# A change to a kernel

A Trainium2 kernel in Tile for eight cores. Each change is traced through the code before it is run; then its result is given, and at the end why.

## The inputs

From the reference program:

~~~python
D_MODEL = 2048
BATCH = 1
SEQ = 256
DEPTH = 1
CHUNK = 64
WINDOW = 128
WINDOW_CHUNKS = WINDOW // CHUNK
ATTN_WIDTH = D_MODEL // 2
ATTN_HEAD_DIM = 64
ATTN_HEADS = ATTN_WIDTH // ATTN_HEAD_DIM
ATTN_KV_HEADS = max(1, ATTN_HEADS // 8)
ATTN_KV_WIDTH = ATTN_KV_HEADS * ATTN_HEAD_DIM
RET_WIDTH = D_MODEL - ATTN_WIDTH
RET_HEADS = 4
RET_HEAD_DIM = RET_WIDTH // RET_HEADS
D_MIX = ATTN_WIDTH + RET_WIDTH
D_FF = ((8 * D_MODEL // 3 + 255) // 256) * 256
ROPE_BASE = 10000.0
EPS = 1e-6
IN_SPLITS = (ATTN_WIDTH, ATTN_KV_WIDTH, ATTN_KV_WIDTH, RET_WIDTH, RET_WIDTH, RET_WIDTH, RET_WIDTH)
D_IN = sum(IN_SPLITS)
kernel_name = 'hybrid_swa_sink_retention_macaron'
_drawn_inputs = setup_float32
def setup_float32(seed: int = 0) -> dict:
    key = jax.random.key(0)
    ks = jax.random.split(key, 16)
    def normal(k, shape, scale):
        return jax.random.normal(k, shape, jnp.float32) * scale
    return {
        'x': normal(ks[0], (BATCH, SEQ, D_MODEL), 1.0),
        'norm_ffn1_w': 1.0 + normal(ks[1], (DEPTH, D_MODEL), 0.02),
        'ffn1_w_gate': normal(ks[2], (DEPTH, D_MODEL, D_FF), D_MODEL ** -0.5),
        'ffn1_w_up': normal(ks[3], (DEPTH, D_MODEL, D_FF), D_MODEL ** -0.5),
        'ffn1_w_down': normal(ks[4], (DEPTH, D_FF, D_MODEL), D_FF ** -0.5),
        'norm_mix_w': 1.0 + normal(ks[5], (DEPTH, D_MODEL), 0.02),
        'w_in': normal(ks[6], (DEPTH, D_MODEL, D_IN), D_MODEL ** -0.5),
        'attn_sinks': normal(ks[7], (DEPTH, ATTN_HEADS), 1.0),
        'ret_gn_w': 1.0 + normal(ks[8], (DEPTH, RET_WIDTH), 0.02),
        'w_out': normal(ks[9], (DEPTH, D_MIX, D_MODEL), D_MIX ** -0.5),
        'norm_ffn2_w': 1.0 + normal(ks[10], (DEPTH, D_MODEL), 0.02),
        'ffn2_w_gate': normal(ks[11], (DEPTH, D_MODEL, D_FF), D_MODEL ** -0.5),
        'ffn2_w_up': normal(ks[12], (DEPTH, D_MODEL, D_FF), D_MODEL ** -0.5),
        'ffn2_w_down': normal(ks[13], (DEPTH, D_FF, D_MODEL), D_FF ** -0.5),
        'norm_final_w': 1.0 + normal(ks[14], (D_MODEL,), 0.02),
    }
def setup_float32(seed=0):
    import zlib
    import numpy as np
    out = dict(_drawn_inputs(seed))
    spreads = {}
    factors = {'norm_ffn1_w': 5.322,
     'norm_mix_w': 3.399,
     'attn_sinks': 171.817,
     'ret_gn_w': 64.432,
     'norm_ffn2_w': 32.869,
     'norm_final_w': 21.64}
    for name, (base, spread) in spreads.items():
        noise = np.random.default_rng([zlib.crc32(name.encode()), seed]).standard_normal(out[name].shape)
        drawn = base * np.exp(spread * noise) if base else spread * noise
        out[name] = __import__('jax').numpy.asarray(drawn.astype(out[name].dtype))
    for name, factor in factors.items():
        out[name] = (out[name] * factor).astype(out[name].dtype)
    return out
def setup_inputs():
    return {k: jnp.asarray(v).astype(jnp.bfloat16) for k, v in setup_float32(0).items()}
~~~

## The kernel

This version passes the check below. Parts that the changes do not touch are left out, as marked.

~~~python
import numpy as np
import ml_dtypes
import concourse.bass as bass
import concourse.tile as tile
from concourse import mybir
from contextlib import ExitStack
BF = mybir.dt.bfloat16
F32 = mybir.dt.float32
ACTF = mybir.ActivationFunctionType
ALU = mybir.AluOpType
AX = mybir.AxisListType
ET = mybir.EngineType
GRP = [list(range(8))]
D = 2048
KT = 16
EPS = 1e-6
def input_shard_spec():
    c8 = ("core_a", "core_b", "hbm")
    return {
        "ffn1_w_gate": (None, None, c8),
        "ffn1_w_up": (None, None, c8),
        "ffn1_w_down": (None, c8, None),
        "ffn2_w_gate": (None, None, c8),
        "ffn2_w_up": (None, None, c8),
        "ffn2_w_down": (None, c8, None),
    }
# ... lines 27 to 54 left out
def kernel(tc, ins, outs):
# ... lines 56 to 60 left out
    small_d = nc.inline_tensor(small_np, name="small_tab")
    pid = nc.partition_id()
    with ExitStack() as es:
        cst = es.enter_context(tc.tile_pool(name="cst", bufs=1))
        wp = es.enter_context(tc.tile_pool(name="wp", bufs=1))
        act = es.enter_context(tc.tile_pool(name="act", bufs=1))
        wk = es.enter_context(tc.tile_pool(name="wk", bufs=3))
        ps = es.enter_context(tc.tile_pool(name="ps", bufs=1, space=bass.MemoryType.PSUM))
        NB = {"gu": 5, "dn": 2, "ex": 1}
        def bank(tag, dtype=F32, shape=(128, 512), name=None):
            return ps.tile(list(shape), dtype, name=name or tag, tag=tag, bufs=NB[tag])
        es.enter_context(tc.manual_schedule(engines={ET.PE, ET.DVE, ET.Activation, ET.Pool, ET.SP}))
        paced = []
        def wload(out, in_, pace=0, after=None):
            i = nc.sync.dma_start(out=out, in_=in_)
            if after is None and pace and len(paced) >= pace:
                after = paced[-pace]
            if after is not None:
                tc.add_manual_dep(i.ins, after.ins.name,
                                  mybir.DependencyInfo(mybir.DependencyClass.Sync, mybir.DependencyReason.DATA),
                                  reason="bounded weight queue")
            paced.append(i)
            return i
        x = ins["x"][0]
        small = cst.tile([128, 448], BF, name="small")
        xin = [wk.tile([128, D], BF, name=f"xin{h}", tag="big4", bufs=5) for h in range(2)]
        nw3s = {0: cst.tile([16, 128], BF, name="nw3"), 16: cst.tile([32, 128], BF, name="nw2")}
        nc.sync.dma_start(out=xin[0][:, 0:1024], in_=x[0:128, 0:1024])
        nc.scalar.dma_start(out=small[:], in_=small_d[:, :])
        nc.scalar.dma_start(out=nw3s[0][:], in_=ins["norm_ffn1_w"].rearrange("o (k p) -> (o k) p", p=128))
        nc.sync.dma_start(out=xin[0][:, 1024:2048], in_=x[0:128, 1024:2048])
        ident = small[:, 0:128]
        sel = small[:, 128:192].rearrange("p (a c) -> p a c", a=2)
        e8 = [small[0:8, 192:320], small[0:8, 320:448]]
        def gu_weights(pref, pace, hook=None):
            g = ins[pref + "_w_gate"][0].rearrange("(k p) c -> p k c", p=128)
            u = ins[pref + "_w_up"][0].rearrange("(k p) c -> p k c", p=128)
            slabs = []
            for s in range(8):
                t = wp.tile([128, 2, 2, 704], BF, name=f"wgu{s}", tag=f"wgu{s}")
                p = pace + 1 if pace and s >= 4 else pace
                wload(t[:, :, 0, :], g[:, 2 * s:2 * s + 2, :], p)
                wload(t[:, :, 1, :], u[:, 2 * s:2 * s + 2, :], p)
                slabs.append(t)
                if hook is not None:
                    hook(s)
            return slabs
        def dn_weights(pref, pace):
            dn = ins[pref + "_w_down"][0]
            wd = []
            wdt = wp.tile([128, 2, 512], BF, name="wdt", tag="wdt")
            for q in range(4):
                t = wp.tile([128, 5, 512], BF, name=f"wd{q}", tag=f"wd{q}")
                src = dn[0:640, q * 512:(q + 1) * 512].rearrange("(t p) c -> p t c", p=128)
                if pace:
                    wload(t[:, 0:3, :], src[:, 0:3, :], pace)
                    wload(t[:, 3:5, :], src[:, 3:5, :], pace)
                else:
                    wload(t[:], src, pace)
                wd.append(t)
                if q == 0:
                    for b in range(2):
                        wload(wdt[b * 64:b * 64 + 64, :, :], dn[640:704, :].rearrange("p (a b c) -> p a b c", b=2, c=512)[:, :, b, :], pace)
            return wd, wdt
        def hook1(s):
            if s == 0:
                for c in (0, 1024):
                    nc.sync.dma_start(out=xin[1][:, c:c + 1024], in_=x[128:256, c:c + 1024])
            if s == 1:
                for j, nm in enumerate(("norm_mix_w", "norm_ffn2_w")):
                    nc.sync.dma_start(out=nw3s[16][j * 16:16 + j * 16, :], in_=ins[nm].rearrange("o (k p) -> (o k) p", p=128))
        S1 = gu_weights("ffn1", 0, hook1)
        samep = cst.tile([128, 528], F32, name="samep")
        nc.sync.dma_start(out=samep[:], in_=samep_d[:, :])
        identf, sel16 = samep[:, 384:512], samep[:, 512:528]
        nws = cst.tile([8, 256], BF, name="nws")
        nc.sync.dma_start(out=nws[:], in_=ins["norm_final_w"].rearrange("(g c) -> g c", c=256))
        hd = pid // 2
        kv = pid // 4
        wd1, wdt1 = dn_weights("ffn1", 0)
        trig = cst.tile([128, 2, 256], F32, name="trig")
        nc.sync.dma_start(out=trig[:], in_=trig_d[:, :].rearrange("p (a s) -> p a s", a=2))
        dec = cst.tile([128, 2, 128], F32, name="dec")
        nc.sync.dma_start(out=dec[:], in_=dec_d[bass.ds(hd, 1), :, :].rearrange("o p (a s) -> (o p) a s", a=2))
        gnw = cst.tile([128, 128], BF, name="gnw")
        nc.sync.dma_start(out=gnw[:], in_=ins["ret_gn_w"][0, bass.ds(pid * 128, 128)].partition_broadcast(128))
        snk = cst.tile([128, 2], BF, name="snk")
        nc.sync.dma_start(out=snk[:], in_=ins["attn_sinks"][0, bass.ds(pid * 2, 2)].partition_broadcast(128))
        xo = [cst.tile([128, 256], BF, name=f"xo{h}") for h in range(2)]
        for h in range(2):
            nc.sync.dma_start(out=xo[h][:], in_=x[bass.ds(pid * 16 + h * 128, 16), :].rearrange("p (g c) -> g p c", c=256))
        win = wp.tile([128, KT, 832], BF, name="win")
        wi = ins["w_in"][0].rearrange("(k p) c -> p k c", p=128)
        segs = [(128, 1280 + (pid % 2) * 1024 + hd * 256, 256), (512, 3328 + pid * 128, 128),
                (0, pid * 128, 128), (384, 1024 + kv * 64, 64), (640, 1152 + kv * 64, 64),
                (704, 4352 + pid * 128, 128)]
        for lo, src, n in segs:
            step = 4 if n > 64 else 8
            for kk in range(0, KT, step):
                wload(win[:, kk:kk + step, lo:lo + n], wi[:, kk:kk + step, bass.ds(src, n)], 4)
        wout = wp.tile([128, 2, D], BF, name="wout")
        for j in range(2):
            for c in range(0, D, 1024):
                wload(wout[:, j, c:c + 1024], ins["w_out"][0, bass.ds(pid * 128 + j * 1024, 128), c:c + 1024], 3)
        g2 = ins["ffn2_w_gate"][0].rearrange("(k p) c -> p k c", p=128)
        u2 = ins["ffn2_w_up"][0].rearrange("(k p) c -> p k c", p=128)
        S2 = []
        def load2(s, a, after=None):
            if a == 0:
                S2.append(wp.tile([128, 2, 2, 704], BF, name=f"wgu{s}", tag=f"wgu{s}"))
            wload(S2[s][:, :, a, :], (g2, u2)[a][:, 2 * s:2 * s + 2, :], 3, after)
        for i in range(2):
            load2(i // 2, i % 2)
        zer = cst.tile([128, 128], BF, name="zer")
        nc.vector.memset(zer[:], 0.0)
        ones = cst.tile([128, 128], F32, name="ones")
        nc.vector.memset(ones[:], 1.0)
        eighth = cst.tile([128, 128], F32, name="eighth")
        nc.vector.memset(eighth[:], 0.125)
        mhalf = cst.tile([128, 16], F32, name="mhalf")
        nc.vector.memset(mhalf[:], -0.5)
        onesb = cst.tile([128, 128], BF, name="onesb")
        nc.gpsimd.memset(onesb[:], 1.0)
        qind = cst.tile([128, 128], BF, name="qind")
        kmask = cst.tile([128, 128], BF, name="kmask")
        nc.gpsimd.memset(qind[:], 0.0)
        nc.gpsimd.memset(kmask[:], 0.0)
        nc.gpsimd.memset(qind[:, 0:64], 1.0)
        nc.gpsimd.memset(kmask[:, 64:128], -1e30)
        selq = cst.tile([128, 8, 128], BF, name="selq")
        nc.gpsimd.memset(selq[:], 0.0)
        for g in range(8):
            nc.gpsimd.tensor_copy(selq[:, g, g::8], small[:, 128:144])
        def rsqrt(out, v):
            nc.gpsimd.tensor_tensor(out=out, in0=v, in1=mhalf[:, 0:v.shape[1]], op=ALU.pow)
        rs_buf = [act.tile([128, D], BF, name=f"rs{h}") for h in range(2)]
        ag_buf = [act.tile([128, 8, 16, KT], BF, name=f"ag{h}") for h in range(2)]
        st_buf = [act.tile([128, 8, 6], F32, name=f"st{h}") for h in range(2)]
        rb_buf = [act.tile([128, 8, 16], F32, name=f"rb{h}") for h in range(2)]
        qk_buf = [act.tile([128, 8, 256], BF, name=f"qk{h}") for h in range(2)]
        rf_buf = act.tile([128, 8], F32, name="rf")
        shared = [t[:] for t in rs_buf + ag_buf + st_buf + rb_buf + qk_buf + [rf_buf]]
        cc = es.enter_context(tc.collective(replica_groups=GRP, shared_outs=shared, sems=30))
        sems = list(cc.sems)
        def gather(dst, src, pattern, kind):
            sem = sems.pop()
            n = cc.remote_dma_broadcast_einops(dst, src, remote_sem=sem, **{kind: pattern})
            cc.wait_inc(sem, n, acquire=[dst])
        mm = nc.tensor.matmul
        aw = cst.tile([128, 1], F32, name="aw")
        nc.scalar.activation(aw[:], mhalf[:, 0:1], ACTF.Square)
        warm = bank("ex")
        for i in range(18):
            mm(warm[:, 0:128], lhsT=zer[:], rhs=zer[:], start=True, stop=True)
        w1t = cst.tile([128, 16], F32, name="w1t")
        w2t = cst.tile([128, 32], F32, name="w2t")
        def norm_cols(dst, a, b, tag="ex"):
            pnw = bank(tag, BF, (128, b - a), "pnw")
            nc.tensor.transpose(pnw[:], nw3s[a][:], ident[0:b - a, 0:b - a])
            nc.vector.tensor_copy(dst[:], pnw[:])
        warm = bank("ex")
        hT1 = [wk.tile([128, KT, 128], BF, name=f"hT1{h}", tag="big4", bufs=5) for h in range(2)]
        rbc = [cst.tile([128, 128], F32, name=f"rbc{h}") for h in range(2)]
        ssq = cst.tile([128, 2], F32, name="ssq1")
        def xpose_t(h, k4, tag):
            pt = bank(tag, BF, (128, 4, 128), "pt")
            for j in range(4):
                k = k4 * 4 + j
                nc.tensor.transpose(pt[:, j, :], xin[h][:, k * 128:(k + 1) * 128], ident)
            return pt
        def xpose_e(h, k4, pt):
            if k4 != 2:
                nc.vector.tensor_tensor(out=hT1[h][:, k4 * 4:k4 * 4 + 4, :], in0=pt[:],
                                        in1=w1t[:, k4 * 4:k4 * 4 + 4].unsqueeze(2).to_broadcast([128, 4, 128]), op=ALU.mult)
            else:
                for j in range(4):
                    k = k4 * 4 + j
                    nc.scalar.activation(hT1[h][:, k, :], pt[:, j, :], ACTF.Copy, scale=w1t[:, k:k + 1])
        def rms1_sq(h):
            junk = wk.tile([128, D], BF, name="junk", tag="big4", bufs=5)
            nc.scalar.activation(junk[:], xin[h][:], ACTF.Square, accum_out=ssq[:, h:h + 1])
        def rms1(h):
            v = wk.tile([128, 1], F32, name="v1")
            nc.vector.tensor_scalar(v[:], ssq[:, h:h + 1], 1.0 / D, EPS, ALU.mult, ALU.add)
            r = wk.tile([128, 1], F32, name="r1")
            rsqrt(r[:], v[:])
            dg = wk.tile([128, 128], F32, name="dg", tag="dg", bufs=2)
            nc.vector.tensor_scalar_mul(dg[:], ident, r[:])
            return dg
        def rms1_mm(h, dg):
            pr = bank("ex")
            mm(pr[:, 0:128], lhsT=ones[:], rhs=dg[:], start=True, stop=True)
            nc.scalar.copy(rbc[h][:], pr[:, 0:128])
        nwb = cst.tile([128, 2, 256], F32, name="nwb")
        def norm_w():
            pw = bank("ex")
            for j in range(2):
                mm(pw[:, j * 256:j * 256 + 256], lhsT=e8[j], rhs=nws[:], start=True, stop=True)
            nc.scalar.copy(nwb[:].rearrange("p j c -> p (j c)"), pw[:])
        def tail_copy(slabs, wgt, s):
            nc.vector.tensor_copy(wgt[:, 2 * s:2 * s + 2, :].rearrange("p k (a c) -> p k a c", a=2), slabs[s][:, :, :, 640:704])
        def pair_mm(pt, slabs, rhs, b, k, st, sp):
            t = slabs[k // 2]
            n = 2 if b < 2 else 1
            for j in range(n):
                c = (2 * b + j) * 128
                for gu in range(2):
                    o = (2 * j + gu) * 128
                    mm(pt[:, o:o + 128], lhsT=t[:, k % 2, gu, c:c + 128], rhs=rhs(k),
                       start=st and j == 0 and gu == 0, stop=sp and j == n - 1 and gu == 1)
        def tail_mm(pt, wgt, rhs, k, sp):
            mm(pt[:, 256:384], lhsT=wgt[:, k, :], rhs=rhs(k), start=False, stop=sp)
        def ev_scale(pt, b, rb):
            w = 512 if b < 2 else 384
            sc = wk.tile([128, 4, 128], F32, name="sc", tag="m1", bufs=3)
            nc.vector.tensor_tensor(out=sc[:, 0:w // 128, :], in0=pt[:, 0:w].rearrange("p (a t) -> p a t", t=128),
                                    in1=rb[:].unsqueeze(1).to_broadcast([128, w // 128, 128]), op=ALU.mult)
            return sc[:].rearrange("p a t -> p (a t)")
        def ev_silu(src, b):
            n = 2 if b < 2 else 1
            sg = wk.tile([128, 2, 128], F32, name="sg", tag="sg", bufs=3)
            v = src[:, 0:n * 256].rearrange("p (j g t) -> p j g t", g=2, t=128)
            nc.scalar.activation(sg[:, 0:n, :], v[:, :, 0, :], ACTF.Silu)
            r = [sg, v, None, None]
            if b == 2:
                s5 = wk.tile([64, 128], F32, name="s5", tag="s5", bufs=1)
                u5 = wk.tile([64, 128], F32, name="u5", tag="u5", bufs=1)
                nc.scalar.activation(s5[:], src[0:64, 256:384], ACTF.Silu)
                nc.scalar.copy(u5[:], src[64:128, 256:384])
                r[2:] = [s5, u5]
            return r
        def ev_mul(hid, b, r):
            n = 2 if b < 2 else 1
            sg, v, s5, u5 = r
            nc.vector.tensor_tensor(out=hid[:, 2 * b:2 * b + n, :], in0=sg[:, 0:n, :], in1=v[:, :, 1, :], op=ALU.mult)
            if b == 2:
                nc.vector.tensor_tensor(out=hid[0:64, 5, :], in0=s5[:], in1=u5[:], op=ALU.mult)
                nc.vector.tensor_tensor(out=hid[64:128, 5, :], in0=s5[:], in1=u5[:], op=ALU.mult)
        def gu_evac(pts, hid, bs, rb):
            pend = []
            for pt, b in zip(pts, bs):
                src = ev_scale(pt, b, rb) if rb is not None else pt[:]
                pend.append((b, ev_silu(src, b)))
                if len(pend) > 1:
                    ev_mul(hid, *pend.pop(0))
            for t in pend:
                ev_mul(hid, *t)
        class Down:
            def __init__(self, hid, wd, wdt, tags=("dn", "dn")):
                self.hid, self.wd, self.wdt, self.tags = hid, wd, wdt, tags
                self.send = wk.tile([128, D], BF, name="send", tag="big4", bufs=5)
                self.p = {}
            def main(self, q, t0, t1):
                if t0 == 0:
                    self.p[q] = bank(self.tags[q // 2])
                for t in range(t0, t1):
                    mm(self.p[q][:], lhsT=self.hid[:, t, :], rhs=self.wd[q][:, t, :], start=t == 0, stop=False)
            def tails(self, pair):
                for b in range(2):
                    q = pair * 2 + b
                    mm(self.p[q][:], lhsT=self.hid[b * 64:b * 64 + 64, 5, :], rhs=self.wdt[b * 64:b * 64 + 64, pair, :], start=False, stop=True)
                for b in range(2):
                    q = pair * 2 + b
                    o = self.send[:, q * 512:(q + 1) * 512]
                    if b == 0:
                        nc.vector.tensor_copy(o, self.p[q][:])
                    else:
                        nc.scalar.copy(o, self.p[q][:])
            def last_main(self, q):
                b = q % 2
                p = [bank(t) for t in ("ex", "dn")] if b else [bank("gu"), bank("gu")]
                for t in range(5):
                    for a in range(2):
                        mm(p[a][:, 0:256], lhsT=self.hid[:, t, :], rhs=self.wd[q][:, t, a * 256:a * 256 + 256], start=t == 0, stop=False)
                for a in range(2):
                    mm(p[a][:, 0:256], lhsT=self.hid[b * 64:b * 64 + 64, 5, :], rhs=self.wdt[b * 64:b * 64 + 64, 1, a * 256:a * 256 + 256], start=False, stop=True)
                o = q * 512
                nc.vector.tensor_copy(self.send[:, o:o + 256], p[0][:, 0:256])
                nc.scalar.copy(self.send[:, o + 256:o + 512], p[1][:, 0:256])
            def pair(self, pair):
                for b in range(2):
                    self.main(pair * 2 + b, 0, 5)
                self.tails(pair)
        xres = [xo[0], xo[1]]
        class Exch:
            def __init__(self, l, h, scale):
                self.l, self.h, self.scale = l, h, scale
                self.tag = "ex" if l == 0 and h == 0 else "dn"
            def send(self, snd, part, n=1024):
                a = part * n
                gather(rs_buf[self.h][:, a:a + n], snd[:, a:a + n], "R (S p) f -> S (R p) f", "rearrange")
            def resid_q(self):
                self.p = bank("gu")
                mm(self.p[:, 0:256], lhsT=samep[:, 256:384], rhs=xres[self.h][:], start=True, stop=False)
            def select_q(self, gs):
                for g in gs:
                    mm(self.p[:, 0:256], lhsT=selq[:, g, :], rhs=rs_buf[self.h][:, g * 256:(g + 1) * 256], start=False, stop=g == 7)
            def select(self, part):
                if part == 0:
                    self.p = bank("ex")
                for a in range(2):
                    for j in (2 * part, 2 * part + 1):
                        g = 2 * j + a
                        mm(self.p[32 * j:32 * j + 32, 0:256], lhsT=sel[:, a, :], rhs=rs_buf[self.h][:, g * 256:(g + 1) * 256],
                           start=a == 0, stop=a == 1)
                if part == 1:
                    self.resid()
            def resid(self):
                self.xn = xn = act.tile([128, 256], F32, name=f"xn{self.l}{self.h}", tag=f"xn{self.h}", bufs=2)
                nc.vector.scalar_tensor_tensor(out=xn[:], in0=self.p[:, 0:256], scalar=self.scale, in1=xres[self.h][:], op0=ALU.mult, op1=ALU.add)
                xres[self.h] = xn
                sq = wk.tile([128, 256], BF, name="sq", tag="sq", bufs=1)
                self.s = wk.tile([128, 1], F32, name="s")
                nc.scalar.activation(sq[:], xn[:], ACTF.Square, accum_out=self.s[:])
            def trans(self):
                p = bank("ex", F32, (128, 2, 128), "ptr")
                for j in range(2):
                    nc.tensor.transpose(p[:, j, :], self.xn[:, j * 128:(j + 1) * 128], identf)
                ho = wk.tile([128, 16, 8, 2], BF, name="ho", tag="ho", bufs=2)
                w = w2t[:, 16 * self.l:16 * self.l + 16].rearrange("p (g j) -> p j g", j=2)
                self.ho_i = nc.vector.tensor_tensor(out=ho[:].rearrange("p t g j -> p j g t"), in0=p[:].rearrange("p j (g t) -> p j g t", t=16),
                                                    in1=w.unsqueeze(3).to_broadcast([128, 2, 8, 16]), op=ALU.mult)
                gather(ag_buf[self.h][:].rearrange("p r t k -> p r (t k)"), ho[:].rearrange("p t g j -> p (t g j)"), "R p f -> S p R f", "repeat")
            def stats(self):
                p2 = bank(self.tag)
                mm(p2[:, 0:1], lhsT=samep[:, 0:128], rhs=self.s[:], start=True, stop=True)
                v = wk.tile([128, 1], F32, name="v")
                nc.vector.tensor_scalar(v[:], p2[:, 0:1], 1.0 / D, EPS, ALU.mult, ALU.add)
                r = wk.tile([128, 1], F32, name="r")
                rsqrt(r[:], v[:])
                self.ss = wk.tile([128, 16], F32, name="ss")
                nc.gpsimd.tensor_tensor(out=self.ss[:], in0=sel16, in1=r[:].to_broadcast([128, 16]), op=ALU.mult)
            def spread(self):
                p3 = bank(self.tag)
                mm(p3[:, 0:16], lhsT=eighth[:], rhs=self.ss[:], start=True, stop=True)
                r16 = wk.tile([128, 16], F32, name="r16")
                nc.scalar.copy(r16[:], p3[:, 0:16])
                gather(rb_buf[self.h][:], r16[:], "R p f -> S p R f", "repeat")
            def fstats(self):
                p2 = bank("ex")
                mm(p2[:, 0:1], lhsT=samep[:, self.h * 128:(self.h + 1) * 128], rhs=self.s[:], start=True, stop=True)
                v = wk.tile([128, 1], F32, name="v")
                nc.vector.tensor_scalar(v[:], p2[:, 0:1], 1.0 / D, EPS, ALU.mult, ALU.add)
                self.r = wk.tile([128, 1], F32, name="r")
                rsqrt(self.r[:], v[:])
            def finish_a(self):
                hn = wk.tile([128, 256], BF, name="hn", tag="hn", bufs=1)
                nc.vector.scalar_tensor_tensor(out=hn[:], in0=self.xn[:], scalar=self.r[:], in1=nwb[:, 0, :], op0=ALU.mult, op1=ALU.mult)
                gather(ag_buf[0][:].rearrange("p r t k -> p r (t k)"), hn[:], "R p f -> S p R f", "repeat")
            def store_a(self):
                for g in range(8):
                    nc.sync.dma_start(
                        out=outs[0][0, 0:128, g * 256:(g + 1) * 256].rearrange("(r p) c -> p r c", p=16),
                        in_=ag_buf[0][g * 16:(g + 1) * 16, :, :, :].rearrange("p r t k -> p r (t k)"))
            def finish_b(self):
                hn = wk.tile([128, 256], BF, name="hn", tag="hn", bufs=1)
                sq = wk.tile([128, 256], BF, name="sq", tag="sq", bufs=1)
                self.s = wk.tile([128, 1], F32, name="s")
                nc.vector.scalar_tensor_tensor(out=hn[:], in0=self.p[:, 0:256], scalar=0.5, in1=nwb[:, 1, :], op0=ALU.mult, op1=ALU.mult)
                nc.scalar.activation(sq[:], self.p[:, 0:256], ACTF.Square, scale=0.5, accum_out=self.s[:])
                gather(ag_buf[1][:].rearrange("p r t k -> p r (t k)"), hn[:], "R p f -> S p R f", "repeat")
                self.fstats()
                gather(rf_buf[:], self.r[:], "R p f -> S p (R f)", "repeat")
            def store_b(self):
                yo = wk.tile([128, 8, 256], BF, name="yo", tag="big4", bufs=5)
                for r in range(8):
                    src = ag_buf[1][:, r, :, :].rearrange("p t k -> p (t k)")
                    if r in (2, 5):
                        nc.scalar.activation(yo[:, r, :], src, ACTF.Copy, scale=rf_buf[:, r:r + 1])
                    else:
                        nc.vector.tensor_scalar_mul(yo[:, r, :], src, rf_buf[:, r:r + 1])
                    if r in (1, 4, 7):
                        r0 = r - 2 if r > 1 else 0
                        nc.sync.dma_start(
                            out=outs[0][0, 128 + r0 * 16:128 + (r + 1) * 16, :].rearrange("(r p) (g c) -> (p g) r c", p=16, c=256),
                            in_=yo[:, r0:r + 1, :])
        def hrhs(h):
            v = ag_buf[h][:].rearrange("p r t k -> p (r t) k")
            return lambda k: v[:, :, k]
        rhs1 = [lambda k, h=h: hT1[h][:, k, :] for h in range(2)]
        wgt1 = wp.tile([128, KT, 128], BF, name="wgt", tag="wgt")
        pts = [xpose_t(0, k4, "dn" if k4 < 2 else "gu") for k4 in range(4)]
        for i in range(8):
            mm(warm[:, 0:128], lhsT=zer[:], rhs=zer[:], start=True, stop=True)
        norm_cols(w1t, 0, 16)
        for k4 in range(4):
            xpose_e(0, k4, pts[k4])
        warm = bank("ex")
        for i in range(16):
            mm(warm[:, 0:128], lhsT=zer[:], rhs=zer[:], start=True, stop=True)
        pA = [bank("gu") for _ in range(3)]
        pB = None
        hidA = wk.tile([128, 6, 128], BF, name="hid", tag="hid", bufs=2)
        hidB = wk.tile([128, 6, 128], BF, name="hid", tag="hid", bufs=2)
        kb = 0
        def b01(k):
            for b in range(2):
                pair_mm(pB[b], S1, rhs1[1], b, k, k == 0, k == KT - 1)
        nfill = (2, 1, 2, 1, 2, 1, 1, 1)
        for s in range(8):
            if s >= 1:
                tail_copy(S1, wgt1, s - 1)
            for k in (2 * s, 2 * s + 1):
                for b in range(3):
                    pair_mm(pA[b], S1, rhs1[0], b, k, k == 0, False if b == 2 else k == KT - 1)
            if s == 0:
                for k4 in range(3):
                    xpose_e(1, k4, xpose_t(1, k4, "dn" if k4 < 2 else "ex"))
                pB = [bank("gu") for _ in range(2)]
            if s >= 1:
                for k in (2 * s - 2, 2 * s - 1):
# ... lines 472 to 497 left out
        dA = Down(hidA, wd1, wdt1)
        eA, eB = Exch(0, 0, 0.5), Exch(0, 1, 0.5)
        dA.pair(0)
        eA.send(dA.send, 0)
        pB2 = bank("gu")
        def b2(k):
            pair_mm(pB2, S1, rhs1[1], 2, k, k == 0, False)
            tail_mm(pB2, wgt1, rhs1[1], k, k == KT - 1)
# ... lines 506 to 511 left out
        gu_evac([pB2], hidB, [2], rbc[1])
        dB = Down(hidB, wd1, wdt1, ("dn", "gu"))
        dB.main(0, 0, 4)
        eA.select(0)
        dB.main(1, 0, 4)
        eA.select(1)
        dB.main(2, 0, 2)
        eA.trans()
        dB.main(2, 2, 4)
        dB.main(0, 4, 5)
        dB.main(1, 4, 5)
        dB.tails(0)
        eB.send(dB.send, 0)
        eA.stats()
        dB.main(3, 0, 4)
        dB.main(2, 4, 5)
        dB.main(3, 4, 5)
        eA.spread()
        dB.tails(1)
        eB.send(dB.send, 1)
        hm = [hrhs(0), hrhs(1)]
        rbv = [rb_buf[h][:].rearrange("p r t -> p (r t)") for h in range(2)]
        kc = act.tile([128, 256], BF, name="kc")
        vr = act.tile([128, 64], BF, name="vr")
        snk8 = cst.tile([128, 2], BF, name="snk8")
        class Mix:
            def __init__(self, h):
                self.h, self.nb = h, h + 1
            def rqk(self, j, k0=0, k1=KT):
                h = self.h
                if j == 0 and k0 == 0:
                    self.pb = bank("gu")
                c = 128 + 128 * j
                for k in range(k0, k1):
                    mm(self.pb[:, j * 128:(j + 1) * 128], lhsT=win[:, k, c:c + 128], rhs=hm[h](k), start=k == 0, stop=k == KT - 1)
            def decs(self):
                h, nb = self.h, self.nb
                self.dr = wk.tile([128, 2, 128], F32, name="dr", tag="tg", bufs=2)
                nc.vector.tensor_tensor(out=self.dr[:, 0:nb, :], in0=dec[:, 0:nb, :], in1=rbv[h].unsqueeze(1).to_broadcast([128, nb, 128]), op=ALU.mult)
            def rot_send(self):
                h = self.h
                m1 = wk.tile([128, 2, 128], F32, name="m1", tag="sg", bufs=3)
                m2 = wk.tile([128, 2, 128], F32, name="m2", tag="sg", bufs=3)
                own = wk.tile([128, 2, 128], BF, name="own", tag="own", bufs=2)
                pbv = self.pb[:, 0:256].rearrange("p (a t) -> p a t", t=128)
                cs = trig[:, 0, h * 128:(h + 1) * 128].unsqueeze(1).to_broadcast([128, 2, 128])
                sn = trig[:, 1, h * 128:(h + 1) * 128].unsqueeze(1).to_broadcast([128, 2, 128])
                nc.vector.tensor_tensor(out=m1[:], in0=pbv, in1=cs, op=ALU.mult)
                nc.vector.tensor_tensor(out=m2[:], in0=pbv, in1=sn, op=ALU.mult)
                nc.vector.tensor_tensor(out=own[:, 0, :], in0=m1[:, 0, :], in1=m2[:, 1, :], op=ALU.subtract)
                nc.vector.tensor_tensor(out=own[:, 1, :], in0=m2[:, 0, :], in1=m1[:, 1, :], op=ALU.add)
                gather(qk_buf[h][:], own[:].rearrange("p a t -> p (a t)"), "R p f -> S p R f", "repeat")
            def rot_recv(self):
                h = self.h
                self.rot = act.tile([128, 4, 128], BF, name=f"rot{h}")
                nc.vector.tensor_copy(self.rot[:].rearrange("p (r a) t -> p r (a t)", r=2), qk_buf[h][:, bass.ds(hd * 2, 2), :])
            def rcol(self):
                h = self.h
                prc = bank("dn" if h == 0 else "ex")
                mm(prc[:, 0:1], lhsT=rbv[h][0:1, :], rhs=ones[0:1, 0:1], start=True, stop=True)
                self.rc = rc = wk.tile([128, 2], F32, name="rc")
                nc.vector.tensor_copy(rc[:, 0:1], prc[:, 0:1])
                nc.vector.tensor_scalar_mul(rc[:, 1:2], prc[:, 0:1], 0.5)
            def vgr(self, k0=0, k1=KT):
                h = self.h
                if k0 == 0:
                    self.pc = bank("gu")
                for k in range(k0, k1):
                    mm(self.pc[:, 0:128], lhsT=hm[h](k), rhs=win[:, k, 512:640], start=k == 0, stop=k == KT - 1)
            def vr_evac(self):
                h = self.h
                self.vt = act.tile([128, 128], BF, name=f"vt{h}")
                nc.scalar.activation(self.vt[:], self.pc[:, 0:128], ACTF.Copy, scale=self.rc[:, 0:1])
            def vga(self):
                h = self.h
                self.pg = bank("gu")
                for k in range(KT):
                    mm(self.pg[:, 0:64], lhsT=hm[h](k), rhs=win[:, k, 640:704], start=k == 0, stop=k == KT - 1)
            def va_evac(self):
                h = self.h
                self.va = act.tile([128, 64], BF, name=f"va{h}")
                nc.scalar.activation(self.va[:], self.pg[:, 0:64], ACTF.Copy, scale=self.rc[:, 0:1])
                src = self.va[64:128, :] if h == 0 else self.va[0:64, :]
                nc.gpsimd.tensor_copy(vr[h * 64:h * 64 + 64, :], src)
            def vgg(self, k0=0, k1=KT):
                h = self.h
                for k in range(k0, k1):
                    mm(self.pg[:, 64:192], lhsT=hm[h](k), rhs=win[:, k, 704:832], start=k == 0, stop=k == KT - 1)
            def vgg_evac(self):
                h, pg, rc = self.h, self.pg, self.rc
                th = wk.tile([128, 128], F32, name="th", tag="th", bufs=1)
                nc.scalar.activation(th[:], pg[:, 64:192], ACTF.Tanh, scale=rc[:, 1:2])
                sl = wk.tile([128, 128], F32, name="sl", tag="sl", bufs=1)
                nc.vector.scalar_tensor_tensor(out=sl[:], in0=th[:], scalar=1.0, in1=pg[:, 64:192], op0=ALU.add, op1=ALU.mult)
                self.gg = act.tile([128, 128], F32, name=f"gg{h}")
                nc.vector.scalar_tensor_tensor(out=self.gg[:], in0=sl[:], scalar=rc[:, 1:2], in1=gnw[:], op0=ALU.mult, op1=ALU.mult)
            def qk0(self):
                h = self.h
                pa = self.pa = bank("gu")
                for k in range(KT):
                    mm(pa[:, 0:128], lhsT=win[:, k, 0:128], rhs=hm[h](k), start=k == 0, stop=k == KT - 1)
            def qk1(self):
                h, pa = self.h, self.pa
                for k in range(KT):
                    mm(pa[:, 128:256], lhsT=win[:, k, 384:512], rhs=hm[h](k), start=k == 0, stop=k == KT - 1)
                self.qT = act.tile([128, 128], BF, name=f"qT{h}")
                nc.vector.tensor_tensor(out=self.qT[:], in0=pa[:, 0:128], in1=rbv[h], op=ALU.mult)
                nc.vector.tensor_tensor(out=kc[:, h * 128:(h + 1) * 128], in0=pa[:, 128:256], in1=rbv[h], op=ALU.mult)
            def ret_s(self):
                h, nb = self.h, self.nb
                pS = bank("gu")
                self.blocks = [(h, 0)] if h == 0 else [(1, 0), (0, 1)]
                for i, (kh, db) in enumerate(self.blocks):
                    for j in range(2):
                        mm(pS[:, i * 128:(i + 1) * 128], lhsT=M[kh].rot[:, 2 + j, :], rhs=self.rot[:, j, :], start=j == 0, stop=j == 1)
                self.pT = act.tile([128, 2, 128], BF, name=f"pT{h}")
                for i, (kh, db) in enumerate(self.blocks):
                    nc.vector.scalar_tensor_tensor(out=self.pT[:, i, :], in0=pS[:, i * 128:(i + 1) * 128], scalar=M[kh].rc[:, 0:1],
                                                   in1=self.dr[:, db, :], op0=ALU.mult, op1=ALU.mult)
            def ret_o(self):
                h, nb = self.h, self.nb
                pR = bank("gu")
                for i, (kh, db) in enumerate(self.blocks):
                    mm(pR[:, 0:128], lhsT=self.pT[:, i, :], rhs=M[kh].vt[:], start=i == 0, stop=i == nb - 1)
                stt = act.tile([128, 6], F32, name=f"stt{h}")
                if True:
                    nc.vector.bn_stats(stt[:], pR[:, 0:128])
                    gather(st_buf[h][:], stt[:], "R p f -> S p R f", "repeat")
                self.ro = act.tile([128, 128], F32, name=f"ro{h}")
                nc.scalar.copy(self.ro[:], pR[:, 0:128])
            def logits(self):
                h = self.h
                tag = "gu" if h == 0 else "dn"
                self.pL = [bank(tag), bank(tag)]
                for hh in range(2):
                    pr = slice(hh * 64, hh * 64 + 64)
                    p1 = slice(hh * 64, hh * 64 + 1)
                    pL = self.pL[hh]
                    if h == 0:
                        mm(pL[:, 0:128], lhsT=self.qT[pr, :], rhs=kc[pr, 0:128], start=True, stop=False)
                        mm(pL[:, 0:128], lhsT=qind[p1, :], rhs=kmask[p1, :], start=False, stop=False)
                    else:
                        for c in range(2):
                            mm(pL[c * 64:c * 64 + 64, 0:128], lhsT=self.qT[pr, c * 64:c * 64 + 64], rhs=kc[pr, 64 + c * 64:192 + c * 64], start=True, stop=False)
                    mm(pL[:, 128:129], lhsT=onesb[p1, :], rhs=snk8[p1, hh:hh + 1], start=False, stop=True)
            def sm1(self):
                mx = wk.tile([128, 2], F32, name="mx")
                for hh in range(2):
                    nc.vector.tensor_reduce(out=mx[:, hh:hh + 1], in_=self.pL[hh][:, 0:129], axis=AX.X, op=ALU.max)
                nm = wk.tile([128, 2], F32, name="nm")
                nc.vector.tensor_scalar_mul(nm[:], mx[:], -0.125)
                self.pe = wk.tile([128, 2, 132], F32, name="pe", tag="pe", bufs=2)
                self.sm = wk.tile([128, 2], F32, name="sm")
                for hh in range(2):
                    nc.scalar.activation(self.pe[:, hh, 0:129], self.pL[hh][:, 0:129], ACTF.Exp, bias=nm[:, hh:hh + 1], scale=0.125, accum_out=self.sm[:, hh:hh + 1])
            def sm2(self):
                rd = wk.tile([128, 2], F32, name="rd")
                nc.vector.reciprocal(rd[:], self.sm[:])
                self.pn = wk.tile([128, 2, 128], BF, name="pn", tag="pn", bufs=2)
                for hh in range(2):
                    nc.vector.tensor_scalar_mul(self.pn[:, hh, :], self.pe[:, hh, 0:128], rd[:, hh:hh + 1])
            def att_x(self):
                pX = bank("gu", BF, (128, 2, 128), "pX")
                for hh in range(2):
                    nc.tensor.transpose(pX[:, hh, :], self.pn[:, hh, :], ident)
                self.pXs = wk.tile([128, 2, 128], BF, name="pXs", tag="pXs", bufs=2)
                nc.vector.tensor_copy(self.pXs[:], pX[:])
            def att_o(self):
                pO = bank("gu")
                for hh in range(2):
                    o = pO[hh * 64:(hh + 1) * 64, :]
                    if self.h == 0:
                        mm(o[:, 0:128], lhsT=self.va[:], rhs=self.pXs[:, hh, :], start=True, stop=True)
                    else:
                        mm(o[:, 0:64], lhsT=vr[:], rhs=self.pXs[:, hh, 0:64], start=True, stop=True)
                        mm(o[:, 64:128], lhsT=self.va[:], rhs=self.pXs[:, hh, 64:128], start=True, stop=True)
                self.ao = act.tile([128, 128], BF, name=f"ao{self.h}")
                nc.scalar.copy(self.ao[:], pO[:, 0:128])
            def gn1(self):
                h = self.h
                self.mv = mv = wk.tile([128, 2], F32, name="mv")
                nc.vector.bn_aggr(mv[:], st_buf[h][:, bass.ds(hd * 2, 2), :].rearrange("p a b -> p (a b)"))
                ve = wk.tile([128, 1], F32, name="ve")
                nc.vector.tensor_scalar(ve[:], mv[:, 1:2], EPS, None, ALU.add)
                self.rg = wk.tile([128, 1], F32, name="rg")
                rsqrt(self.rg[:], ve[:])
            def gn2(self):
                mv, rg = self.mv, self.rg
                cn = wk.tile([128, 128], F32, name="cn", tag="cn", bufs=1)
                nc.vector.tensor_scalar(cn[:], self.ro[:], mv[:, 0:1], rg[:], ALU.subtract, ALU.mult)
                self.rt = wk.tile([128, 128], BF, name="rt", tag="rt", bufs=2)
                nc.vector.tensor_tensor(out=self.rt[:], in0=cn[:], in1=self.gg[:], op=ALU.mult)
            def ret_t(self):
                pY = bank("gu", BF, (128, 128), "pY")
                nc.tensor.transpose(pY[:], self.rt[:], ident)
                self.rT = act.tile([128, 128], BF, name=f"rT{self.h}")
                nc.scalar.copy(self.rT[:], pY[:])
            def out_ao(self):
                self.po = [bank("dn"), bank("dn"), bank("gu"), bank("gu")]
                for q in range(4):
                    mm(self.po[q][:], lhsT=self.ao[:], rhs=wout[:, 0, q * 512:(q + 1) * 512], start=True, stop=False)
            def outproj(self, e):
                send = wk.tile([128, D], BF, name="send", tag="big4", bufs=5)
                p = self.po
                for q in range(4):
                    mm(p[q][:], lhsT=self.rT[:], rhs=wout[:, 1, q * 512:(q + 1) * 512], start=False, stop=True)
                    if q % 2 == 0:
                        nc.vector.tensor_copy(send[:, q * 512:(q + 1) * 512], p[q][:])
                    else:
                        self.out_i = nc.scalar.copy(send[:, q * 512:(q + 1) * 512], p[q][:])
                        e.send(send, q // 2)
        nc.vector.tensor_scalar_mul(snk8[:], snk[:], 8.0)
        M = [Mix(0), Mix(1)]
        A, B = M
        fA, fB = Exch(1, 0, 1.0), Exch(1, 1, 1.0)
        nc.scalar.activation(aw[:], mhalf[:, 0:1], ACTF.Exp)
        for kk in range(0, KT, 8):
            nc.scalar.copy(win[:, kk:kk + 8, 448:512], win[:, kk:kk + 8, 384:448])
        A.rqk(0)
        A.rqk(1)
        A.rot_send()
        eB.select(0)
        A.qk0()
        A.decs()
        A.qk1()
        A.rcol()
        eB.select(1)
        A.vgr(0, 8)
        A.logits()
        A.vgr(8, KT)
        eB.trans()
        A.vr_evac()
        A.sm1()
        A.vga()
        A.va_evac()
        A.rot_recv()
        A.ret_s()
        eB.stats()
        A.vgg(0, 8)
        A.ret_o()
        A.sm2()
        A.vgg(8, KT)
        A.vgg_evac()
        A.att_x()
        eB.spread()
        A.att_o()
        A.gn1()
        A.gn2()
        B.rqk(0)
        B.rqk(1)
        B.rot_send()
        A.ret_t()
        B.qk0()
        A.out_ao()
        A.outproj(fA)
        for i in (2, 3, 4):
            load2(i // 2, i % 2, A.out_i if i == 2 else None)
        B.rcol()
        B.decs()
        B.qk1()
        B.vgr()
        B.vr_evac()
        B.logits()
        B.sm1()
        fA.select(0)
        B.vga()
        B.va_evac()
        fA.select(1)
        B.vgg()
        fA.trans()
        B.rot_recv()
        B.sm2()
        for i in range(5, 16):
            load2(i // 2, i % 2, fA.ho_i if i == 5 else None)
        wd2, wdt2 = [], wp.tile([128, 2, 512], BF, name="wdt", tag="wdt")
        def load_wd2(q, after=None):
            dn = ins["ffn2_w_down"][0]
            t = wp.tile([128, 5, 512], BF, name=f"wd{q}", tag=f"wd{q}")
            src = dn[0:640, q * 512:(q + 1) * 512].rearrange("(t p) c -> p t c", p=128)
            wload(t[:, 0:3, :], src[:, 0:3, :], 3, after)
            wload(t[:, 3:5, :], src[:, 3:5, :], 3)
            wd2.append(t)
            if q == 0:
                for b in range(2):
                    wload(wdt2[b * 64:b * 64 + 64, :, :], dn[640:704, :].rearrange("p (a b c) -> p a b c", b=2, c=512)[:, :, b, :], 3)
        load_wd2(0)
        B.ret_s()
        fA.stats()
        B.vgg_evac()
        B.ret_o()
        B.att_x()
        fA.spread()
        B.att_o()
        B.gn1()
        B.gn2()
        B.out_ao()
        B.ret_t()
        B.outproj(fB)
        wgt2 = wp.tile([128, KT, 128], BF, name="wgt", tag="wgt")
        rhs2 = [hrhs(0), hrhs(1)]
        gA, gB = Exch(2, 0, 0.5), Exch(2, 1, 0.5)
        hid2 = [wk.tile([128, 6, 128], BF, name="hid", tag="hid", bufs=2) for _ in range(2)]
        pA = [bank("gu") for _ in range(3)]
        def select_b():
            fB.select(0)
            fB.select(1)
        def trans_b():
            fB.trans()
            for q in range(1, 4):
                load_wd2(q, fB.ho_i if q == 1 else None)
        between = {
            7: [select_b],
            9: [trans_b],
            10: [fB.stats],
            13: [fB.spread],
        }
        for k in range(KT):
            for f in between.get(k, ()):
                f()
            for b in range(3):
                pair_mm(pA[b], S2, rhs2[0], b, k, k == 0, False if b == 2 else k == KT - 1)
            if k % 2 == 1:
                tail_copy(S2, wgt2, k // 2)
            if k >= 4:
                tail_mm(pA[2], wgt2, rhs2[0], k - 4, False)
        for k in range(12, 16):
            tail_mm(pA[2], wgt2, rhs2[0], k, k == 15)
        gu_evac(pA, hid2[0], range(3), rbv[0])
        def gu_bank(h, b):
            pt = bank("gu")
            for k in range(KT):
                pair_mm(pt, S2, rhs2[h], b, k, k == 0, k == KT - 1 and b < 2)
                if b == 2:
                    tail_mm(pt, wgt2, rhs2[h], k, k == KT - 1)
            gu_evac([pt], hid2[h], [b], rbv[h])
        dA2 = Down(hid2[0], wd2, wdt2)
        gu_bank(1, 0)
        dA2.pair(0)
# ... lines 850 to 853 left out
        gA.send(dA2.send, 1)
        pB2 = bank("gu")
        for k in range(KT):
            pair_mm(pB2, S2, rhs2[1], 2, k, k == 0, False)
# ... lines 858 to 866 left out
        gA.store_a()
        dB2 = Down(hid2[1], wd2, wdt2, ("dn", "gu"))
        dB2.main(0, 0, 4)
        dB2.main(1, 0, 4)
# ... lines 871 to 884 left out
~~~

## The check

Each version is built for the chip and then run in the instruction-level simulator with its race detector on. The run must end, and the outputs must be finite and agree with the reference within bounds. A version can fail by a data race, a semaphore race, a deadlock, NaN or inf, wrong values, a read of memory that it has not written, or a refusal by the build. The simulator fills memory that was never written with NaN and refuses most reads of bytes that still belong to an earlier tile. Tile gives a tile its slot at its first write; tiles of one tag take their slots in the order in which the code first writes them, while other ready work may be reordered; a deadlock over slots is found when the kernel is built.

## Change 1, to the kernel above

~~~diff
--- before.py
+++ after.py
@@ -154,14 +154,13 @@
         segs = [(128, 1280 + (pid % 2) * 1024 + hd * 256, 256), (512, 3328 + pid * 128, 128),
                 (0, pid * 128, 128), (384, 1024 + kv * 64, 64), (640, 1152 + kv * 64, 64),
                 (704, 4352 + pid * 128, 128)]
-        for lo, src, n in segs:
+        def load_win(lo, src, n, kk, step, after=None):
+            wload(win[:, kk:kk + step, lo:lo + n], wi[:, kk:kk + step, bass.ds(src, n)], 4, after)
+        for lo, src, n in segs[:-1]:
             step = 4 if n > 64 else 8
             for kk in range(0, KT, step):
-                wload(win[:, kk:kk + step, lo:lo + n], wi[:, kk:kk + step, bass.ds(src, n)], 4)
-        wout = wp.tile([128, 2, D], BF, name="wout")
-        for j in range(2):
-            for c in range(0, D, 1024):
-                wload(wout[:, j, c:c + 1024], ins["w_out"][0, bass.ds(pid * 128 + j * 1024, 128), c:c + 1024], 3)
+                load_win(lo, src, n, kk, step)
+        load_win(*segs[-1], 0, 4)
         g2 = ins["ffn2_w_gate"][0].rearrange("(k p) c -> p k c", p=128)
         u2 = ins["ffn2_w_up"][0].rearrange("(k p) c -> p k c", p=128)
         S2 = []
@@ -169,8 +168,6 @@
             if a == 0:
                 S2.append(wp.tile([128, 2, 2, 704], BF, name=f"wgu{s}", tag=f"wgu{s}"))
             wload(S2[s][:, :, a, :], (g2, u2)[a][:, 2 * s:2 * s + 2, :], 3, after)
-        for i in range(2):
-            load2(i // 2, i % 2)
         zer = cst.tile([128, 128], BF, name="zer")
         nc.vector.memset(zer[:], 0.0)
         ones = cst.tile([128, 128], F32, name="ones")
@@ -559,7 +556,7 @@
                 nc.vector.tensor_tensor(out=m1[:], in0=pbv, in1=cs, op=ALU.mult)
                 nc.vector.tensor_tensor(out=m2[:], in0=pbv, in1=sn, op=ALU.mult)
                 nc.vector.tensor_tensor(out=own[:, 0, :], in0=m1[:, 0, :], in1=m2[:, 1, :], op=ALU.subtract)
-                nc.vector.tensor_tensor(out=own[:, 1, :], in0=m2[:, 0, :], in1=m1[:, 1, :], op=ALU.add)
+                self.own_i = nc.vector.tensor_tensor(out=own[:, 1, :], in0=m2[:, 0, :], in1=m1[:, 1, :], op=ALU.add)
                 gather(qk_buf[h][:], own[:].rearrange("p a t -> p (a t)"), "R p f -> S p R f", "repeat")
             def rot_recv(self):
                 h = self.h
@@ -702,7 +699,7 @@
                 self.rt = wk.tile([128, 128], BF, name="rt", tag="rt", bufs=2)
                 nc.vector.tensor_tensor(out=self.rt[:], in0=cn[:], in1=self.gg[:], op=ALU.mult)
             def ret_t(self):
-                pY = bank("gu", BF, (128, 128), "pY")
+                pY = bank("ex", BF, (128, 128), "pY")
                 nc.tensor.transpose(pY[:], self.rt[:], ident)
                 self.rT = act.tile([128, 128], BF, name=f"rT{self.h}")
                 nc.scalar.copy(self.rT[:], pY[:])
@@ -730,31 +727,37 @@
         A.rqk(0)
         A.rqk(1)
         A.rot_send()
+        for kk in (4, 8, 12):
+            load_win(*segs[-1], kk, 4, A.own_i if kk == 4 else None)
+        wout = wp.tile([128, 2, D], BF, name="wout")
+        for j in range(2):
+            for c in range(0, D, 1024):
+                wload(wout[:, j, c:c + 1024], ins["w_out"][0, bass.ds(pid * 128 + j * 1024, 128), c:c + 1024], 3)
+        for i in range(2):
+            load2(i // 2, i % 2)
         eB.select(0)
         A.qk0()
         A.decs()
         A.qk1()
         A.rcol()
+        A.vgr()
         eB.select(1)
-        A.vgr(0, 8)
         A.logits()
-        A.vgr(8, KT)
-        eB.trans()
         A.vr_evac()
         A.sm1()
         A.vga()
+        eB.trans()
         A.va_evac()
         A.rot_recv()
         A.ret_s()
         eB.stats()
-        A.vgg(0, 8)
         A.ret_o()
         A.sm2()
-        A.vgg(8, KT)
-        A.vgg_evac()
         A.att_x()
         eB.spread()
         A.att_o()
+        A.vgg()
+        A.vgg_evac()
         A.gn1()
         A.gn2()
         B.rqk(0)
@@ -800,13 +803,9 @@
         B.vgg_evac()
         B.ret_o()
         B.att_x()
-        fA.spread()
         B.att_o()
         B.gn1()
         B.gn2()
-        B.out_ao()
-        B.ret_t()
-        B.outproj(fB)
         wgt2 = wp.tile([128, KT, 128], BF, name="wgt", tag="wgt")
         rhs2 = [hrhs(0), hrhs(1)]
         gA, gB = Exch(2, 0, 0.5), Exch(2, 1, 0.5)
@@ -820,10 +819,14 @@
             for q in range(1, 4):
                 load_wd2(q, fB.ho_i if q == 1 else None)
         between = {
-            7: [select_b],
-            9: [trans_b],
-            10: [fB.stats],
-            13: [fB.spread],
+            1: [fA.spread],
+            2: [B.out_ao],
+            3: [B.ret_t],
+            4: [lambda: B.outproj(fB)],
+            9: [select_b],
+            11: [trans_b],
+            12: [fB.stats],
+            15: [fB.spread],
         }
         for k in range(KT):
             for f in between.get(k, ()):
~~~

### Trace

**Step 1. Hunks in order.**
(a) The `win` loads become `load_win`. Five segments and the first four-row piece of the sixth (columns 704:832) stay early, and the `wout` tile with its loads is removed there.
(b) The two early `load2` calls are removed.
(c) `rot_send` keeps `self.own_i`.
(d) `ret_t` takes `pY` from tag "ex" instead of "gu".
(e) After `A.rot_send()` come the three remaining `win` pieces, `wout` and `load2` 0 and 1. `A.vgr` is whole and before `eB.select(1)`, `eB.trans` comes after `A.vga`, and `A.vgg`/`vgg_evac` come after `A.att_o`.
(f) `fA.spread`, `B.out_ao`, `B.ret_t` and `B.outproj(fB)` leave the straight code.
(g) They return inside the k loop at 1 to 4, and fB's select, trans, stats and spread move to 9, 11, 12 and 15.

**Step 2. Is `win` still filled?** `segs[-1]` is `(704, 4352 + pid * 128, 128)`, so `load_win(*segs[-1], 0, 4)` binds lo=704, n=128, kk=0, step=4 and writes rows 0:4. The later loop with kk = 4, 8, 12 writes 4:8, 8:12 and 12:16. The five earlier segments cover columns 128:384, 512:640, 0:128, 384:448 and 640:704, and `nc.scalar.copy(win[:, kk:kk + 8, 448:512], ...)` fills 448:512. Columns 704:832 are read only by `vgg`, and the first call, `A.vgg()`, stands well after the three loads. All bytes have a writer ahead of their first read.

**Step 3. `after=A.own_i` and the SP queue.** The load at kk=4 waits for the last DVE add of `A.rot_send`. Can SP, being in order, hold something that add needs? The add needs `trig`, win columns 128:384 and `ag_buf[0]`, whose DMAs and gather all come earlier in the code. Loads queued behind are the `win` pieces at kk=8 and kk=12, `wout`, S2[0] and later ones; none feeds `own_i`. `own_i` is set by `A.rot_send()` one line before its use, and is the same kind of value as `ho_i`. With `after` given, the pacing branch is skipped; the following loads index `paced[-4]` or `paced[-3]`, which long since exist. No cycle here.

**Step 4. `wout` and S2.** `wout` is assigned before `A.out_ao` reads it through the closure. `load2(0,0)` appends S2[0] and `load2(0,1)` fills its other half; i=2 then appends S2[1], and i=4 appends S2[2]. The index `S2[s]` therefore matches at each call. Slot wgu0 needs S1[0]'s readers, which are all earlier. Later issue only relaxes that wait. Sizes and tags are unchanged, so SBUF space does not grow.

**Step 5. "gu" slots through mixer A (five).** First-write order is pb, pa, pc, pL0, pL1, pg, pS, pR, pX, pO. The first five fill the slots. pg needs pb, freed by `rot_send`; pS can take pa, freed by the evacuations in `qk1`; pR can take pc, freed by `vr_evac`. pX and pO use the two pL slots, freed by `sm1`, or those of pS and pR. pg is now held until after `att_o`, so at pO the live set is at most pg and recent short-lived tiles. B's pb follows with at least four recyclable slots. Does `vgg` starting with `start=k == 0` in pg's bank spoil `va`? The 0:64 group ended at `stop=k == KT - 1`, and first_mm clears bits, not data (PSUM page of the Trainium skill), so 0:64 keeps its values; `va_evac` also precedes it.

**Step 6. The "ex" slot (one).** The order is: eB.select's p (select(0) to resid in select(1)), eB.trans, A.ret_t, B.rcol, fA.select's p, fA.trans, B.ret_t, fB.select's p, fB.trans. Between `eB.select(0)` and `(1)` stand qk0, decs, qk1, rcol and vgr: `A.rcol` takes "dn" since h is 0, qk0 and vgr take "gu", qk1 writes into qk0's bank, and decs takes no bank. Between `fA.select(0)` and `(1)` stand `B.vga` and `B.va_evac`, neither on "ex". pY is freed by the ACT copy into `rT`; for B this is at k=3, before select_b at k=9. No two "ex" tiles need to be live together. The bf16 transpose has unit step and even runs, so each element lands at its address.

**Step 7. "gu" and "dn" in the k loop.** Before it come B's pg, pS, pR, pX, pO, all with evacuations written earlier. At k=0 pA[0..2] take three slots. At k=2 `out_ao` takes dn, dn, gu, gu: 3 + 2 = 5, exactly the limit. Had `ret_t` stayed on "gu" it would have asked for a sixth slot while po was waiting for its `rT`; the hunk (d) line closes that. On "dn", fA.stats' p2 is freed by its tensor_scalar, and spread's p3 at k=1 by `nc.scalar.copy(r16[:], ...)`, which nothing later blocks. po's dn banks are freed at k=4, then used by stats at k=12 and spread at k=15. `gu_bank(1, 0)` after the loop finds po's gu slots free.

**Step 8. Can PE hang in the loop?** k=0 matmuls need `ag_buf[0]` (all cores' `fA.trans`) and S2[0]. `fA.trans` needs A's outproj from every core and nothing from B's outproj, so putting B's work behind k=0 and k=1 makes no cross-core cycle. At k=4 S2[2]'s second half waits on `fA.ho_i`, earlier. At k=9 `fB.select` needs every core's send at k=4. The `load_wd2(1)` wait on `fB.ho_i` is queued behind all S2 loads. DVE at k=4 runs behind tail_copy 0 and 1, whose slabs S2[0] and S2[1] depend on `own_i` and `A.out_i` at the latest.

**Step 9. Cross-core overwriting of shared buffers.** ag_buf[0]: the late reader `A.vgg` feeds gg, rt, rT and the outproj send; `fA.trans` needs that send from all eight cores. Hence no core writes before a peer has read. rb_buf[0]: `A.qk1`, `A.decs` and `A.rcol` feed qT, dr and rc, thus ao and ro, thus the same send; `fA.spread` stands after it. rs_buf[1]: `B.outproj` needs st_buf[1] from all peers, each after B's projections, which needed every core's `eB.trans` and so both eB selects. ag_buf[1] and rb_buf[1]: B's reads feed B's send, received before `fB.trans` and `fB.spread`. Each gather pops its own semaphore, and the count of calls is unchanged. These chains hold.

**Step 10. Values and rest.** `A.vgg_evac` still precedes `gn2`, which reads `gg`; `vr_evac` still follows `rcol`. `self.ss` of fA survives to k=1, where `fA.spread` reads it; the next "ss" tile comes with `fB.stats` at k=12. `gu_evac(pA, ..., rbv[0])` comes after `fA.spread`, and `gu_bank(1, 0)` after `fB.trans` and `fB.spread`. xn for B is produced at k=9, before trans at k=11. Lines 850 to 884 (partly left out) are not altered.

**Step 11. Weighing.** No fault emerged. The riskiest point is the k=2 demand for two more "gu" banks while three pA groups are open; `pY = bank("ex", BF, (128, 128), "pY")` closes it with exactly five in use. Next is the later `A.vgg` read of `ag_buf[0]`, closed by `in1=self.gg[:]` in `gn2` feeding the send. The forecast is that the version should pass.

Verdict before the run: it passes the check (chance of passing: 86 in 100).

### Result

The version passed the check.

## Why change 1 passed

A near version deadlocked:

~~~text
concourse.bass_interp.DeadlockException: Deadlock detected!
Tile pY_1494 (needed by I-1495, InstMatmult from kernel.py::703) is waiting for a slot of tag 'gu' of pool 'ps' (bufs=5); all of that tag's slots are held by gu_1446, gu_1447, gu_1448, gu_1478, gu_1479.
If the tiles on a line above must be live at the same time, raise bufs= for their tag or give some of them another tag.
Core 0, ins I-1497, InstTensorCopy from kernel.py::705 deadlocked waiting for instruction I-1495, InstMatmult from kernel.py::703 to complete in instruction I-1497
[cut]
~~~

From that version to this one:

~~~diff
--- before.py
+++ after.py
@@ -700,5 +700,5 @@
                 nc.vector.tensor_tensor(out=self.rt[:], in0=cn[:], in1=self.gg[:], op=ALU.mult)
             def ret_t(self):
-                pY = bank("gu", BF, (128, 128), "pY")
+                pY = bank("ex", BF, (128, 128), "pY")
                 nc.tensor.transpose(pY[:], self.rt[:], ident)
                 self.rT = act.tile([128, 128], BF, name=f"rT{self.h}")
~~~

The tightest place is the "gu" tag at k=2 to k=4 of the `for k in range(KT)` loop. `pA = [bank("gu") for _ in range(3)]` is first written at k=0, and its tiles stay open until the `gu_evac` after the loop. `B.out_ao` at k=2 takes `bank("dn"), bank("dn"), bank("gu"), bank("gu")`. That makes 3 + 2 = 5, all of `"gu": 5`. The two `po` tiles are freed only by the copies in `B.outproj` at k=4, whose matmuls read `self.rT`, which `B.ret_t` produces at k=3 through `pY`.

With `pY` on "gu" the chain closes on itself: `pY` needs a sixth slot, and every holder comes free only behind the transpose. The near version's message says so: `pY_1494` waits, and the slots are held by gu_1446 to gu_1448 (likely `pA`) and gu_1478, gu_1479 (likely the `po` pair). `pY = bank("ex", ...)` takes the tile out of that count. The single "ex" slot is free there: `fA.trans` has been evacuated before the loop, and `fB.select` comes at k=9.

The kernel before the change kept `pY` on "gu" safely because `B.outproj(fB)` stood ahead of the first `pA` matmul. The rule is the tag's slot count, from the code and the message.

The trace in hindsight. Step 7 decided it: it counted 3 + 2 = 5 "gu" tiles and foretold the sixth request that the near version's message prints. Step 6 supplied the other half, that no two "ex" tiles must live together. The simulator pass settles, for the simulator only, the cross-core ordering of step 9 and the reordered loads of steps 2 to 4. Step 10 took the lines after `dA2.pair(0)`, partly left out, as unaltered, which the diff bears out. A run on the chip: not run.

To carry over. When work that holds PSUM tiles moves into a loop whose accumulators stay open, count the live tiles of each tag at that trip, including any temporary tile that the holders' release depends on.
